# A change to a kernel

A Trainium2 kernel in raw Bass. Each change is traced through the code before it is run; then its result is given, and at the end why.

## The inputs

From the reference program:

~~~python
D_MODEL = 1024
BATCH = 1
SEQ = 256
DEPTH = 2
DEC_BATCH = 1
DEC_SEQ = 64
PAST_LEN = 128
CHUNK = 64
WINDOW = 128
HEAD_DIM = 64
SWA_HEADS = 8
SWA_KV_HEADS = 2
FOX_HEADS = 8
D_FF = 2816
CONV_W = 3
ROPE_THETA = 10000.0
Q_BLOCK = 128
LN_EPS = 1e-5
NEG = -1e30
ALPHA = (2.0 * DEPTH) ** 0.25
BETA = (8.0 * DEPTH) ** -0.25
SWA_Q = SWA_HEADS * HEAD_DIM
SWA_KV = SWA_KV_HEADS * HEAD_DIM
FOX_W = FOX_HEADS * HEAD_DIM
SIZES = [SWA_Q, SWA_KV, SWA_KV, FOX_W, FOX_W, FOX_W, FOX_HEADS, D_MODEL, D_MODEL]
SPLIT_AT = [int(v) for v in np.cumsum(SIZES)[:-1]]
D_IN = int(sum(SIZES))
V_COLS = [(SWA_Q + SWA_KV, SWA_Q + 2 * SWA_KV), (SWA_Q + 2 * SWA_KV + 2 * FOX_W, SWA_Q + 2 * SWA_KV + 3 * FOX_W)]
SCALE = HEAD_DIM ** -0.5
kernel_name = 'hybrid_swa_sink_fox_convffn_stream_step'
_drawn_inputs = setup_inputs
def setup_inputs(seed: int = 0) -> dict:
    key = jax.random.key(seed)
    ks = jax.random.split(key, 32)
    f32 = jnp.float32
    nrm = lambda k, shape, s: jax.random.normal(k, shape, f32) * s
    swa_rows = min(WINDOW, PAST_LEN)
    col_scale = jnp.ones((D_IN,), f32)
    for lo, hi in V_COLS:
        col_scale = col_scale.at[lo:hi].set(BETA)
    return {
        'x_prompt': nrm(ks[0], (BATCH, SEQ, D_MODEL), 1.0),
        'x_sample': nrm(ks[1], (DEC_BATCH, DEC_SEQ, D_MODEL), 1.0),
        'cache_swa_k': nrm(ks[2], (DEPTH, DEC_BATCH, swa_rows, SWA_KV_HEADS, HEAD_DIM), 1.0),
        'cache_swa_v': nrm(ks[3], (DEPTH, DEC_BATCH, swa_rows, SWA_KV_HEADS, HEAD_DIM), 1.0),
        'cache_fox_k': nrm(ks[4], (DEPTH, DEC_BATCH, PAST_LEN, FOX_HEADS, HEAD_DIM), 1.0),
        'cache_fox_v': nrm(ks[5], (DEPTH, DEC_BATCH, PAST_LEN, FOX_HEADS, HEAD_DIM), 1.0),
        'cache_fox_logf': jax.nn.log_sigmoid(1.0 + nrm(ks[6], (DEPTH, DEC_BATCH, PAST_LEN, FOX_HEADS), 1.0)),
        'state_conv': nrm(ks[7], (DEPTH, DEC_BATCH, CONV_W - 1, D_FF), 1.0),
        'w_in': nrm(ks[8], (DEPTH, D_MODEL, D_IN), D_MODEL ** -0.5) * col_scale,
        'b_f': 1.0 + nrm(ks[9], (DEPTH, FOX_HEADS), 0.1),
        'attn_sink': nrm(ks[10], (DEPTH, SWA_HEADS), 0.1),
        'w_pa': nrm(ks[11], (DEPTH, SWA_Q, D_MODEL), SWA_Q ** -0.5),
        'w_pb': nrm(ks[12], (DEPTH, FOX_W, D_MODEL), FOX_W ** -0.5),
        'w_o': nrm(ks[13], (DEPTH, D_MODEL, D_MODEL), D_MODEL ** -0.5) * BETA,
        'ln1_g': 1.0 + nrm(ks[14], (DEPTH, D_MODEL), 0.02),
        'ln1_b': nrm(ks[15], (DEPTH, D_MODEL), 0.02),
        'w_gate': nrm(ks[16], (DEPTH, D_MODEL, D_FF), D_MODEL ** -0.5),
        'w_up': nrm(ks[17], (DEPTH, D_MODEL, D_FF), D_MODEL ** -0.5) * BETA,
        'conv_w': nrm(ks[18], (DEPTH, CONV_W, D_FF), CONV_W ** -0.5),
        'conv_b': nrm(ks[19], (DEPTH, D_FF), 0.01),
        'w_down': nrm(ks[20], (DEPTH, D_FF, D_MODEL), D_FF ** -0.5) * BETA,
        'ln2_g': 1.0 + nrm(ks[21], (DEPTH, D_MODEL), 0.02),
        'ln2_b': nrm(ks[22], (DEPTH, D_MODEL), 0.02),
    }
def setup_inputs(seed=0):
    import zlib
    import numpy as np
    out = dict(_drawn_inputs(seed))
    spreads = {}
    factors = {'cache_fox_k': 4.098,
     'cache_fox_v': 2.743,
     'cache_fox_logf': 8.0,
     'state_conv': 3.173,
     'attn_sink': 64.0,
     'conv_b': 35.562}
    for name, (base, spread) in spreads.items():
        noise = np.random.default_rng([zlib.crc32(name.encode()), seed]).standard_normal(out[name].shape)
        drawn = base * np.exp(spread * noise) if base else spread * noise
        out[name] = __import__('jax').numpy.asarray(drawn.astype(out[name].dtype))
    for name, factor in factors.items():
        out[name] = (out[name] * factor).astype(out[name].dtype)
    return out
~~~

## The kernel

This version passes the check below. Parts that the changes do not touch are left out, as marked.

~~~python
from contextlib import ExitStack
import numpy as np
import concourse.bass as bass
from concourse import mybir
P = 128
F32, F32R, BF16 = mybir.dt.float32, mybir.dt.float32r, mybir.dt.bfloat16
ALU = mybir.AluOpType
ACT = mybir.ActivationFunctionType
AX = mybir.AxisListType
DM, TP, TS, DEPTH, PAST = 1024, 256, 64, 2, 128
HD, DFF, CONV = 64, 2816, 3
CHUNK = 64
ALPHA = (2.0 * DEPTH) ** 0.25
SCALE = HD ** -0.5
# ... lines 15 to 17 left out
TOK = TP + TS
KC = DM // P
FT = DFF // P
KEYS = TOK + PAST
KV = 10
NH = 8
PAIRS = 8
C_QA, C_KA, C_VA, C_QB, C_KB, C_VB, C_F, C_GA, C_GB = 0, 512, 640, 768, 1280, 1792, 2304, 2312, 3336
P_STATE, P_CW, P_CB = 0, 2 * FT, 5 * FT
P_LN1G = 6 * FT
P_LN1B, P_LN2G, P_LN2B = P_LN1G + KC, P_LN1G + 2 * KC, P_LN1G + 3 * KC
P_ALL = P_LN1G + 4 * KC
ROWS_A = 5 * FT
ROWS_B = P_ALL - ROWS_A
CF_ID, CF_ROT, CF_MEAN, CF_COS, CF_SIN = 0, 128, 256, 384, 384 + TOK
CF_ALL = CF_SIN + TOK
CB_ID, CB_FOX, CB_SWA, CB_SMP, CB_SEL, CB_SELS = 0, 128, 512, 896, 1088, 1088 + NH * P
CB_ALL = CB_SELS + 4 * P
SLOTS = 4
# ... lines 37 to 50 left out
UNITS = unit_list()
# ... lines 52 to 54 left out
AT = {u[:2] + ((u[2],) if u[0] == "down" else ()): n for n, u in enumerate(UNITS) if u}
# ... lines 56 to 58 left out
def credit(u):
    n = 1
    while u + n < NU and UNITS[u + n] is None:
# ... lines 62 to 64 left out
for _u in UNITS:
    if _u is None:
        continue
    if _u[0] == "pab":
        TILES += [("pa", _u[1]), ("pb", _u[1])]
    elif _u[0] != "down" or _u[2] == 0:
        TILES.append(_u[:2])
NT = len(TILES)
TILE = {t: n for n, t in enumerate(TILES)}
BY_SCALAR = ("forget", "ka", "va", "qa", "kb", "vb", "qb", "ga", "gb", "gate")
COPIED = {t: n + 1 for n, t in enumerate([t for t in TILES if t[0] in BY_SCALAR])}
N_COPIED = len(COPIED)
def last_unit(tile):
    kind, i = tile
    return AT[("pab", i)] if kind in ("pa", "pb") else AT[("down", i, 2)] if kind == "down" else AT[tile]
SCHEDULE = {}
def at_unit(u, *step):
    SCHEDULE.setdefault(u, []).append(step)
TOP = -1
# ... lines 84 to 90 stand in the diff
at_unit(5, "logft", 0)
at_unit(5, "kv", 0)
at_unit(5, "kv", 1)
at_unit(6, "rope", 3)
at_unit(7, "rope", 4)
for _t in range(8):
    at_unit(9 + _t + (_t >= 4), "kv", 2 + _t)
for _p in range(PAIRS):
    _a = 8 + 3 * _p
    at_unit(_a, "scores", _p)
    at_unit(_a + 1, "soften", _p)
    at_unit(_a + 2, "turn", _p)
    at_unit(_a + 4, "values", _p)
at_unit(AT[("wo", 1)], "shift", 0)
at_unit(AT[("down", 1, 2)], "shift", 1)
NORM_UNITS = [AT[("wo", KC - 1)], AT[("down", KC - 1, 2)]]
at_unit(NORM_UNITS[0], "norm", 0)
at_unit(NORM_UNITS[1], "norm", 1)
at_unit(AT[("down", 0, 1)], "tails", 0)
USES = []
# ... lines 111 to 125 stand in the diff
STORES_KV = 8
def constants():
    f = np.zeros((P, CF_ALL), np.float32)
    f[:, CF_ID:CF_ID + P] = np.eye(P)
    for m in range(P):
        f[m + 32 if m % 64 < 32 else m - 32, CF_ROT + m] = -1.0 if m % 64 < 32 else 1.0
    f[:, CF_MEAN:CF_MEAN + P] = 1.0 / DM
# ... lines 133 to 157 left out
def build(nc, A, O):
    (y_prompt, y_sample, p_swa_k, p_swa_v, p_fox_k, p_fox_v, p_logf, p_conv,
     s_swa_k, s_swa_v, s_fox_k, s_fox_v, s_logf, s_conv) = O
    with ExitStack() as ctx:
        def sb(name, shape, dt=F32):
            return ctx.enter_context(nc.sbuf_tensor(name, shape, dt))
        def sem(name):
            return ctx.enter_context(nc.semaphore(name))
# ... lines 166 to 168 left out
        xT = sb("xT", [P, KC, TOK])
        act_hi = sb("act_hi", [P, KC, TOK], F32R)
# ... lines 171 to 173 left out
        def within(name, first, shape, dt=F32):
# ... lines 175 to 183 left out
        gates = sb("gates", [P, 2 * KC, TOK])
# ... lines 185 to 190 left out
        par = sb("par", [P, P_ALL])
# ... lines 192 to 197 left out
        logf = sb("logf", [NH, TOK])
# ... lines 199 to 208 left out
        roped_b = sb("roped_b", [P, TOK])
        probs = sb("probs", [P, 2, 960])
# ... lines 211 to 216 left out
        a_ext = sb("a_ext", [P, 2, EXT])
        conv = sb("conv", [P, 2, EXT - 2])
        hf = stage
        tails = sb("tails", [P, 4 * FT])
# ... lines 221 to 230 stand in the diff
        id32, rot = cf[:, CF_ID:CF_ID + P], cf[:, CF_ROT:CF_ROT + P]
        mean_w = cf[:, CF_MEAN:CF_MEAN + P]
        cos, sin = cf[:, CF_COS:CF_COS + TOK], cf[:, CF_SIN:CF_SIN + TOK]
        id16 = cb[:, CB_ID:CB_ID + P]
        cb_wide = kv[:].rearrange("p a b -> p (a b)")[:, 0:CB_ALL]
        masks_in, masks_ready = sem("masks_in"), sem("masks_ready")
        tables_in = sem("tables_in")
        matrices_in = sem("matrices_in")
        x_in = [sem("x_in0"), sem("x_in1")]
        landed = [sem(f"landed{i}") for i in range(SLOTS)]
        inputs_in = sem("inputs_in")
        hi_made, lo_made = sem("hi_made"), sem("lo_made")
        unit_used = sem("unit_used")
        copied = sem("copied")
        a_gated, b_gated = sem("a_gated"), sem("b_gated")
        spare_done = sem("spare_done")
        cache_turned, logf_turned = sem("cache_turned"), sem("logf_turned")
        params_ready = sem("params_ready")
        x_copied = sem("x_copied")
        x_hi_made, x_split = sem("x_hi_made"), sem("x_split")
        z_ready, log_ready, logf_ready, f_ready = sem("z_ready"), sem("log_ready"), sem("logf_ready"), sem("f_ready")
        roped = sem("roped")
        kv_turned = sem("kv_turned")
        max_ready, exp_done, sink_done, probs_ready = (sem("max_ready"), sem("exp_done"), sem("sink_done"),
                                                       sem("probs_ready"))
        turned_act, turned_dve = sem("turned_act"), sem("turned_dve")
        o_hi_made, o_split = sem("o_hi_made"), sem("o_split")
# ... lines 258 to 264 stand in the diff
                                                           sem("conv_done"))
        gelu_done, h_ready, h_hi_made, h_split = sem("gelu_done"), sem("h_ready"), sem("h_hi_made"), sem("h_split")
        tail_copied, tails_turned = sem("tail_copied"), sem("tails_turned")
        y_copied, y_stored = sem("y_copied"), sem("y_stored")
        rows_free = sem("rows_free")
        kv_stored, logf_stored, conv_stored, stored = (sem("kv_stored"), sem("logf_stored"), sem("conv_stored"),
                                                       sem("stored"))
        set_once = sem("set_once")
        act_chain, dve_chain = sem("act_chain"), sem("dve_chain")
        gate_pass = sem("gate_pass")
        def n(l, k, per):
            return l * per + k
        def unit_n(l, u):
            return l * NU + u
        def released(l, key):
            kind, i = key
            return {"params": (params_ready, n(l, 1, 1)), "cache": (cache_turned, n(l, i + 1, 2)),
                    "rope": (roped, n(l, i + 1, 5)), "logft": (logf_turned, n(l, 1, 1)),
                    "kv": (kv_turned, n(l, i + 1, KV)), "tails": (tails_turned, n(l, 1, 1)),
                    "s0": (exp_done, n(l, 3 * i + 1, 3 * PAIRS)), "s1": (exp_done, n(l, 3 * i + 2, 3 * PAIRS)),
# ... lines 285 to 292 stand in the diff
                return copied, n(l, COPIED[tile], N_COPIED)
            return {"pa": (a_gated, n(l, i + 1, KC)), "pb": (b_gated, n(l, i + 1, KC)),
                    "wo": (r_ready, n(l, i + 1, 2 * KC)), "down": (r_ready, n(l, KC + i + 1, 2 * KC)),
                    "up": (h_ready, n(l, i + 1, FT))}[kind]
        per_slot = [0] * SLOTS
        landed_at = []
        for u in range(NU):
            if UNITS[u]:
                per_slot[u % SLOTS] += 16 * unit_dmas(u)
            landed_at.append(per_slot[u % SLOTS])
        Y_BANKS = bank[4:7] + bank[0:3]
        block = ctx.enter_context(nc.Block())
        def value_stage(i):
            return 1 if i == 1 else i % 2
        def spare(l, key):
            return bank[4 + USE[key] % 4], FIRST + n(l, USE[key] + 1, N_USES)
        def width(u):
            kind, _, c = UNITS[u]
            return (DOWN_CHUNKS[c][1] - DOWN_CHUNKS[c][0] if kind == "down" else KC) * P
        GROUPS = [(0, 0, P), (0, P, TP), (1, 0, P), (1, P, TP), (2, 0, TS + PAST)]
        @block.sync
        def _(sp):
            sp.dma_start(cf[:, 0:CF_COS], A["const_f"][:, 0:CF_COS]).then_inc(matrices_in, 16)
            for half in range(2):
                cols = slice(half * DM // 2, (half + 1) * DM // 2)
# ... lines 318 to 320 left out
            def columns(w, l, c0, width=P):
                return w[l].rearrange("(c p) e -> p c e", p=P)[:, :, c0:c0 + width]
            def small_inputs(l):
                def load(dst, src):
                    sp.dma_start(dst, src).then_inc(inputs_in, 16)
# ... lines 326 to 330 left out
                for k, name in enumerate(("ln1_g", "ln1_b", "ln2_g", "ln2_b")):
# ... lines 332 to 338 left out
            with sp.Fori(0, DEPTH) as l:
                for u in range(NU):
# ... lines 341 to 364 left out
                    else:
                        w, c0 = {"ka": ("w_in", C_KA), "va": ("w_in", C_VA), "kb": ("w_in", C_KB),
# ... lines 367 to 369 left out
                        sp.dma_start(dst, columns(A[w], l, c0 + i * P)).then_inc(landed[slot], 16)
# ... lines 371 to 379 left out
        def _(pool):
# ... lines 381 to 423 left out
        def _(pe):
            def claim(l, key):
                at = USE[key]
                back = at - 4
                while back >= 0 and USES[back] is None:
                    back -= 4
                if back >= 0:
                    pe.wait_ge(*released(l, USES[back]))
                elif at < 3:
                    pe.wait_ge(var_ready, n(l, 2, 2))
                return bank[4 + at % 4]
# ... lines 435 to 439 left out
            def products(out, slot, n_chunks, hi, lo, k0, begin, end, ready=None, c0=0):
                for c in range(n_chunks):
# ... lines 442 to 446 left out
                    mm = pe.matmul(out, wl, hi[:, k0 + c, :], start=False, stop=end and c == n_chunks - 1)
                return mm
            def group(l, u0, count):
# ... lines 450 to 452 left out
                for c in range(KC):
                    pe.wait_ge(x_split, n(l, split_n + c + 1, 2 * KC))
                    for k, out in enumerate(outs):
                        mm = products(out, (u0 + k) % SLOTS, 1, act_hi, act_lo, c, c == 0, c == KC - 1, c0=c)
                        if c == KC - 1:
                            mm.then_inc(unit_used, 1)
            def unit(l, u):
# ... lines 460 to 468 left out
                if kind == "pab":
                    for part, k0 in (("pa", 0), ("pb", 4)):
                        out = claim_tile(l, (part, i))
                        mm = products(out[:, 0:TOK], slot, 4, o_hi, o_lo, k0, True, True, ready, c0=k0)
                elif kind == "down":
                    k0, k1 = DOWN_CHUNKS[c]
                    out = claim_tile(l, ("down", i)) if c == 0 else bank[TILE[("down", i)] % 4]
                    mm = products(out[:, 0:TOK], slot, k1 - k0, h_hi, h_lo, k0, c == 0, c == 2, ready)
                else:
                    out = claim_tile(l, (kind, i))
                    mm = products(out[:, 0:TOK], slot, KC, act_hi, act_lo, 0, True, True, ready)
                mm.then_inc(unit_used, credit(u))
            def done(mm):
                mm.then_inc(spare_done, 1)
# ... lines 483 to 489 left out
            def step(l, kind, i):
# ... lines 491 to 494 left out
                elif kind == "cache" and i == 0:
                    pe.wait_ge(inputs_in, 16 * n(l, LANDED_INPUTS, LANDED_INPUTS))
                    b = claim(l, ("cache", 0))
                    for t in range(4):
                        mm = turned(b[:, t * P:(t + 1) * P], kcache[:, (t + 1) * P:(t + 2) * P])
# ... lines 500 to 504 left out
                elif kind == "rope":
                    b = claim(l, ("rope", i))
                    src = ("ka", 0) if i == 0 else ("qa", i - 1)
                    pe.wait_ge(copied, n(l, COPIED[src], N_COPIED))
                    x = stage[:, 0, :] if i == 0 else qT[:, i - 1, :]
                    done(pe.matmul(b[:, 0:TOK], rot, x, start=True, stop=True))
                elif kind == "logft":
# ... lines 512 to 514 left out
                    for t in range(3):
                        w = P if t < 2 else TS
                        mm = turned(b[0:w, t * NH:(t + 1) * NH], logf[:, t * P:t * P + w])
                    done(mm)
                elif kind == "kv":
                    b = claim(l, ("kv", i))
                    if i == 0:
                        pe.wait_ge(roped, n(l, 1, 5))
                        src = kT[:, 0, :]
                    else:
                        pe.wait_ge(copied, n(l, COPIED[KV_TILES[i]], N_COPIED))
                        src = kT[:, i - 1, :] if 2 <= i < 6 else stage[:, value_stage(i), :]
                    for t in range(3):
                        w = P if t < 2 else TS
                        mm = turned(b[0:w, t * P:(t + 1) * P], src[:, t * P:t * P + w])
                    done(mm)
                elif kind == "scores":
                    scores(l, i)
                elif kind == "turn":
                    pe.wait_ge(probs_ready, n(l, i + 1, PAIRS))
                    pr = probs[:, i % 2, :]
                    for hd in range(2):
                        b = claim(l, (f"t{hd}", i))
                        for k in range(3):
                            c0 = 3 * P * hd + k * P
                            mm = turned(b[:, k * P:(k + 1) * P], pr[:, c0:c0 + P])
                        done(mm)
                    b = claim(l, ("t2", i))
                    turned(b[:, 0:P], pr[:, 6 * P + TS:6 * P + TS + PAST])
                    done(turned(b[0:TS, P:2 * P], pr[:, 6 * P:6 * P + TS]))
                elif kind == "values":
                    values(l, i)
                elif kind == "shift":
                    pe.wait_ge(r_ready, n(l, KC * i + 1, 2 * KC))
                    b = claim(l, ("shift", i))
# ... lines 550 to 576 stand in the diff
                    done(turned(b[0:4 * FT, 0:P], tails[:]))
            def scores(l, p):
                fox = p >= 4
                pe.wait_ge(masks_ready, 1)
# ... lines 581 to 587 left out
                for hd in range(2):
                    b = claim(l, (f"s{hd}", p))
# ... lines 590 to 597 left out
                    done(pe.matmul(b[:, 0:3 * P], id16, cb[:, mask:mask + 3 * P], start=False, stop=True))
                b = claim(l, ("s2", p))
                settled()
                for hd in range(2):
                    rows = slice(hd * HD, (hd + 1) * HD)
                    mm = pe.matmul(b[rows, 0:TS + PAST], qT[rows, p, TP:TOK], k[rows, TP:KEYS],
                                   start=True, stop=not fox)
                if fox:
                    pe.matmul(b[:, 0:TS + PAST], cb[0:72, CB_SELS + (p - 4) * P:CB_SELS + (p - 3) * P],
                              fparts[:, 3 * P:3 * P + TS + PAST], start=False, stop=False)
                    mm = pe.matmul(b[:, 0:TS + PAST], id16, cb[:, CB_SMP:CB_SMP + TS + PAST], start=False, stop=True)
                done(mm)
            def values(l, p):
# ... lines 611 to 617 left out
                for hd in range(2):
# ... lines 619 to 624 left out
                    pe.matmul(b[rows, P:TP], kv[:, 0, v], pt[:, P:2 * P], start=False, stop=False,
                              skip_group_check=True)
                    pe.matmul(b[rows, P:TP], kv[:, 1, v], pt[:, 2 * P:3 * P], start=False, stop=True,
                              skip_group_check=True)
                    pe.matmul(b[rows, TP:TOK], vcache[:, vc], probs_t[:, 2, sample], start=False, stop=False,
                              skip_group_check=True)
                    mm = pe.matmul(b[rows, TP:TOK], kv[0:TS, 2, v],
                                   probs_t[0:TS, 2, P + hd * TS:P + (hd + 1) * TS], start=False, stop=True,
                                   skip_group_check=True)
                done(mm)
            pe.wait_ge(matrices_in, 16)
            for o in range(KC):
# ... lines 637 to 640 left out
                for t in range(3):
                    w = P if t < 2 else TS
                    mm = turned(bank[4 + o % 4][:, t * P:t * P + w], xin[0:w, t, o * P:(o + 1) * P])
# ... lines 644 to 654 left out
            for k in range(6):
                half, t = k // 3, k % 3
                w = P if t < 2 else TS
                for c in range(4):
                    o = 4 * half + c
                    pe.wait_ge(x_split, DEPTH * 2 * KC + o + 1)
                    mm = turned(Y_BANKS[k][0:w, c * P:(c + 1) * P], xT[:, o, t * P:t * P + w])
                done(mm)
        @block.scalar
        def _(act):
            sc = nc.scalar
            chain = [0]
            def link(ins):
                chain[0] += 1
                ins.then_inc(act_chain, 1)
                act.wait_ge(act_chain, chain[0])
            def hi_part(l, u):
                kind, _, c = UNITS[u]
# ... lines 673 to 678 left out
            def tile_wait(l, tile):
                act.wait_ge(unit_used, SLOTS + unit_n(l, last_unit(tile) + 1))
                return bank[TILE[tile] % 4]
            def after(l, u):
                kind, i, c = UNITS[u]
                if kind == "forget":
                    b = tile_wait(l, ("forget", 0))
                    act.wait_ge(inputs_in, 16 * n(l, LANDED_INPUTS, LANDED_INPUTS))
                    sc.activation(fz[:], b[0:NH, 0:TOK], ACT.Identity, bias=b_f[:]).then_inc(copied, 1)
                elif kind in ("qa", "qb"):
                    b = tile_wait(l, (kind, i))
                    sc.activation(qT[:, i + (4 if kind == "qb" else 0), :], b[:, 0:TOK], ACT.Copy,
                                  scale=SCALE).then_inc(copied, 1)
                elif kind == "kb":
                    b = tile_wait(l, (kind, i))
                    sc.copy(kT[:, 1 + i, 0:TOK], b[:, 0:TOK]).then_inc(copied, 1)
                elif kind in ("ka", "va", "vb"):
                    b = tile_wait(l, (kind, i))
                    k = 0 if kind == "ka" else value_stage(1 if kind == "va" else 6 + i)
                    if kind == "vb":
                        back = ("kv", 6 + i - 2) if i >= 2 else ("kv", 1)
                        act.wait_ge(spare_done, spare(l, back)[1])
                        act.wait_ge(roped, n(l, 1, 5))
                    sc.copy(stage[:, k, :], b[:, 0:TOK]).then_inc(copied, 1)
                elif kind in ("ga", "gb"):
# ... lines 704 to 712 stand in the diff
                    if i >= 2:
                        act.wait_ge(conv_done, n(l, i - 1, FT))
                    sc.copy(e[:, 2:2 + TP], b[:, 0:TP])
                    sc.copy(e[:, 4 + TP:4 + TOK], b[:, TP:TOK]).then_inc(copied, 1)
# ... lines 717 to 719 left out
                    sc.activation(conv[:, i % 2, :], e[:, 2:4 + TOK], ACT.Identity,
                                  bias=par[:, P_CB + i:P_CB + i + 1],
                                  scale=par[:, P_CW + 2 * FT + i:P_CW + 2 * FT + i + 1]).then_inc(conv_begun, 1)
                    if i > 0:
                        h_part(l, i - 1)
                elif kind == "up":
                    act.wait_ge(conv_done, n(l, i + 1, FT))
                    sc.activation(conv[:, i % 2, :], conv[:, i % 2, :], ACT.Gelu_apprx_tanh).then_inc(gelu_done, 1)
                elif kind == "down" and i == 0 and c == 0:
# ... lines 729 to 734 stand in the diff
                        act.wait_ge(shifted, n(l, norm + 1, 2))
                    else:
                        act.wait_ge(r_ready, n(l, KC * norm + k + 1, 2 * KC))
                    sc.activation(gates[:, KC + k, :], gates[:, k, :], ACT.Square).then_inc(squared, 1)
            def h_part(l, j):
# ... lines 740 to 742 left out
                sc.copy(h_hi[:, j, :], hf[:, j % 2, :]).then_inc(h_hi_made, 1)
            def step(l, kind, i):
                if kind == "logf":
                    act.wait_ge(copied, n(l, COPIED[("forget", 0)], N_COPIED))
                    link(sc.activation(fe[:], fz[:], ACT.Abs))
                    link(sc.activation(fe[:], fe[:], ACT.Exp, scale=-1.0))
                    sc.activation(fe[:], fe[:], ACT.Ln, bias=1.0).then_inc(log_ready, 1)
                elif kind == "scores":
                    pr = probs[:, i % 2, :]
                    for g, (key, c0, w) in enumerate(GROUPS):
                        b, v = spare(l, (f"s{key}", i))
                        src = b[:, c0:c0 + w]
                        if g == 0:
                            act.wait_ge(max_ready, n(l, i + 1, PAIRS))
                            if i >= 2:
                                act.wait_ge(spare_done, spare(l, ("t2", i - 2))[1])
                        at = 3 * P * key + c0
# ... lines 760 to 763 left out
                    if i < 4:
                        sc.activation(sink_e[:, i, :], sink_e[:, i, :], ACT.Exp).then_inc(sink_done, 1)
                elif kind == "turn":
                    if i > 0:
                        act.wait_ge(spare_done, spare(l, ("o", i - 1))[1])
                    b, v = spare(l, ("t0", i))
                    act.wait_ge(spare_done, v)
                    sc.copy(probs_t[:, 0, :], b[:, 0:3 * P]).then_inc(turned_act, 1)
                    b, v = spare(l, ("t2", i))
                    act.wait_ge(spare_done, v)
                    sc.copy(probs_t[:, 2, 0:P], b[:, 0:P])
                    sc.copy(probs_t[0:TS, 2, P:2 * P], b[0:TS, P:2 * P]).then_inc(turned_act, 1)
                elif kind == "values":
                    b, v = spare(l, ("o", i))
                    act.wait_ge(spare_done, v)
                    sc.copy(o_hi[:, i, :], b[:, 0:TOK]).then_inc(o_hi_made, 1)
                elif kind == "shift":
                    b, v = spare(l, ("shift", i))
                    act.wait_ge(spare_done, v)
                    sc.activation(shift, b[:, 0:TOK], ACT.Copy, scale=float(KC)).then_inc(shift_ready, 1)
                    sc.activation(warm[:], eps_t[:], ACT.Sqrt)
# ... lines 785 to 797 stand in the diff
            act.wait_ge(set_once, 4)
            for o in range(KC):
                act.wait_ge(x_copied, o + 1)
                sc.copy(act_hi[:, o, :], xT[:, o, :]).then_inc(x_hi_made, 1)
            for u in range(AHEAD):
                hi_part(0, u)
            with act.Fori(0, DEPTH) as l:
# ... lines 805 to 809 left out
                    step(l, kind, i)
                for u in range(NU):
                    if u + AHEAD >= NU:
                        with act.If(l < DEPTH - 1):
# ... lines 814 to 819 stand in the diff
                        step(l, kind, i)
        @block.vector
        def _(dve):
            ve = nc.vector
            chain = [0]
            def link(ins):
                chain[0] += 1
                ins.then_inc(dve_chain, 1)
                dve.wait_ge(dve_chain, chain[0])
            def lo_part(l, u):
# ... lines 830 to 833 left out
                ve.tensor_tensor(w_lo[:, slot, :, :].rearrange("p c e -> p (c e)")[:, 0:w], raw[:, slot, 0:w],
                                 hi.bitcast(F32), ALU.subtract).then_inc(lo_made, credit(u))
            def tile_wait(l, tile):
                dve.wait_ge(unit_used, SLOTS + unit_n(l, last_unit(tile) + 1))
                return bank[TILE[tile] % 4]
            def after(l, u):
                kind, i, c = UNITS[u]
                if kind == "pab":
                    b = tile_wait(l, ("pa", i))
                    dve.wait_ge(copied, n(l, COPIED[("gb", i)], N_COPIED))
                    ma, g = merged_a[:, i % 2, :], gates[:, i, :]
                    if i >= 2:
                        dve.wait_ge(m_split, n(l, i - 1, KC))
                    ve.scalar_tensor_tensor(ma, g, 1.0, b[:, 0:TOK], ALU.add, ALU.mult).then_inc(a_gated, 1)
                    b = tile_wait(l, ("pb", i))
                    gb = gates[:, KC + i, :]
                    ve.scalar_tensor_tensor(gb, gb, 1.0, b[:, 0:TOK], ALU.add, ALU.mult).then_inc(b_gated, 1)
                    dve.wait_ge(b_gated, n(l, i + 1, KC))
# ... lines 852 to 859 stand in the diff
                    e, cv = a_ext[:, i % 2, :], conv[:, i % 2, :]
                    if i == 0:
                        history(l, 0)
                    if i + 1 < FT:
# ... lines 864 to 868 left out
                    link(ve.scalar_tensor_tensor(cv, e[:, 1:3 + TOK], par[:, P_CW + FT + i:P_CW + FT + i + 1], cv,
                                                 ALU.mult, ALU.add))
                    ve.scalar_tensor_tensor(cv, e[:, 0:2 + TOK], par[:, P_CW + i:P_CW + i + 1], cv, ALU.mult,
                                            ALU.add).then_inc(conv_done, 1)
                    if i > 0:
                        h_part(l, i - 1)
                elif kind == "up":
# ... lines 876 to 880 left out
                    ve.tensor_tensor(h[:, 0:TP], cv[:, 0:TP], b[:, 0:TP], ALU.mult)
                    ve.tensor_tensor(h[:, TP:TOK], cv[:, TP + 2:TOK + 2], b[:, TP:TOK],
                                     ALU.mult).then_inc(h_ready, 1)
                elif kind == "down" and i == 0 and c == 0:
                    h_part(l, FT - 1)
            def merged_lo(l, i):
                dve.wait_ge(m_hi_made, n(l, i + 1, KC))
                ve.scalar_tensor_tensor(act_lo[:, i, :], merged_a[:, i % 2, :], 0.5, act_hi[:, i, :].bitcast(F32),
                                        ALU.mult, ALU.subtract).then_inc(m_split, 1)
            def norm_tile(l, kind, norm, o):
                b = tile_wait(l, (kind, o))
                if o < FROM_SHIFTED:
                    ve.scalar_tensor_tensor(gates[:, o, :], xT[:, o, :], ALPHA, b[:, 0:TOK], ALU.mult,
                                            ALU.add).then_inc(r_ready, 1)
                else:
                    ve.tensor_tensor(gates[:, o, :], gates[:, o, :], b[:, 0:TOK], ALU.add).then_inc(r_ready, 1)
                if o == FROM_SHIFTED - 1:
                    dve.wait_ge(shift_ready, n(l, norm + 1, 2))
                    dve.wait_ge(r_ready, n(l, KC * norm + o + 1, 2 * KC))
                    first = gates[:, 0:FROM_SHIFTED, :]
                    ve.tensor_tensor(first, first, shift.unsqueeze(1).to_broadcast([P, FROM_SHIFTED, TOK]),
                                     ALU.subtract).then_inc(shifted, 1)
# ... lines 903 to 905 left out
                for k in {3: (1,), 4: (2, 3), 5: (4,), 6: (5, 6)}.get(o, ()):
                    dve.wait_ge(squared, n(l, KC * norm + k + 1, 2 * KC))
                    if k >= FROM_SHIFTED:
                        dve.wait_ge(r_ready, n(l, KC * norm + k + 1, 2 * KC))
                    ve.tensor_tensor(sum_q, gates[:, 0, :] if k == 1 else sum_q, gates[:, k, :], ALU.add)
                    ins = ve.tensor_tensor(sum_sq, gates[:, KC, :] if k == 1 else sum_sq, gates[:, KC + k, :], ALU.add)
# ... lines 912 to 921 left out
            def h_part(l, j):
                dve.wait_ge(h_hi_made, n(l, j + 1, FT))
                ve.tensor_tensor(h_lo[:, j, :], hf[:, j % 2, :], h_hi[:, j, :].bitcast(F32),
                                 ALU.subtract).then_inc(h_split, 1)
            def step(l, kind, i):
                if kind == "params":
                    b, v = spare(l, ("params", 0))
                    dve.wait_ge(spare_done, v)
                    ve.tensor_copy(par[:], b[:, 0:P_ALL]).then_inc(params_ready, 1)
# ... lines 931 to 933 left out
                    link(ve.tensor_copy(sink5[64:P, :, 4], sinks[64:P, 4:8]))
                    dve.wait_ge(params_ready, n(l, 1, 1))
                elif kind == "cache" and i == 0:
                    b, v = spare(l, ("cache", 0))
                    dve.wait_ge(spare_done, v)
                    ve.tensor_copy(kT[:, 1:5, TOK:KEYS],
                                   b[:, 0:4 * P].rearrange("p (t c) -> p t c", t=4)).then_inc(cache_turned, 1)
                elif kind == "cache":
                    b, v = spare(l, ("cache", 1))
                    dve.wait_ge(spare_done, v)
                    ve.tensor_copy(kT[:, 0, TOK:KEYS], b[:, 0:P])
                    ve.tensor_copy(logf_c[:], b[0:NH, P:2 * P]).then_inc(cache_turned, 1)
                    dve.wait_ge(cache_turned, n(l, 2, 2))
# ... lines 947 to 952 stand in the diff
                    link(ve.tensor_tensor_scan(fsum[:, cache0:NF], ones8[:, 0:PAST], logf_c[:], 0.0, ALU.mult,
                                               ALU.add))
# ... lines 955 to 960 stand in the diff
                    ve.tensor_copy(fparts[32:32 + NH, :], fmid[:])
                    link(ve.tensor_tensor(fres[:], fres[:], fmid[:], ALU.subtract))
                    ve.tensor_copy(fparts[64:64 + NH, :], fres[:]).then_inc(f_ready, 1)
                elif kind == "logft":
                    b, v = spare(l, ("logft", 0))
                    dve.wait_ge(spare_done, v)
# ... lines 967 to 969 left out
                elif kind == "rope":
                    x = stage[:, 0, :] if i == 0 else qT[:, i - 1, :]
                    out = kT[:, 0, 0:TOK] if i == 0 else qT[:, i - 1, :]
                    b, v = spare(l, ("rope", i))
                    dve.wait_ge(spare_done, v)
# ... lines 975 to 977 left out
                    ve.tensor_tensor(roped_b[:], sin, b[:, 0:TOK], ALU.mult)
                    link(ve.tensor_tensor(roped_a[:], x, cos, ALU.mult))
                    ve.tensor_tensor(out, roped_a[:], roped_b[:], ALU.add).then_inc(roped, 1)
                elif kind == "kv":
                    b, v = spare(l, ("kv", i))
                    dve.wait_ge(spare_done, v)
# ... lines 984 to 987 left out
                elif kind == "scores":
                    for g, (key, c0, w) in enumerate(GROUPS):
                        b, v = spare(l, (f"s{key}", i))
                        if g in (0, 2, 4):
                            dve.wait_ge(spare_done, v)
                        ins = ve.tensor_reduce(nmax[:, i, g:g + 1], b[:, c0:c0 + w], AX.X, ALU.max, negate=True)
                    if i < 4:
                        link(ins)
                        link(ve.scalar_tensor_tensor(nmax[:, i, :], sink5[:, i, :], -1.0, nmax[:, i, :], ALU.mult,
                                                     ALU.min))
                        ins = ve.tensor_tensor(sink_e[:, i, :], sink5[:, i, :], nmax[:, i, :], ALU.add)
                    ins.then_inc(max_ready, 1)
                elif kind == "soften":
                    dve.wait_ge(exp_done, n(l, 3 * i + 3, 3 * PAIRS))
                    if i < 4:
                        dve.wait_ge(sink_done, n(l, i + 1, 4))
                        link(ve.tensor_tensor(den[:, i, :], den[:, i, :], sink_e[:, i, :], ALU.add))
                    link(ve.reciprocal(rden[:, i, :], den[:, i, :]))
                    for g, (key, c0, w) in enumerate(GROUPS):
                        pr = probs[:, i % 2, 3 * P * key + c0:3 * P * key + c0 + w]
                        ins = ve.tensor_scalar(pr, pr, rden[:, i, g:g + 1], None, ALU.mult)
                    ins.then_inc(probs_ready, 1)
                elif kind == "turn":
                    if i > 0:
                        dve.wait_ge(spare_done, spare(l, ("o", i - 1))[1])
                    b, v = spare(l, ("t1", i))
                    dve.wait_ge(spare_done, v)
                    ve.tensor_copy(probs_t[:, 1, :], b[:, 0:3 * P]).then_inc(turned_dve, 1)
                elif kind == "values":
                    b, v = spare(l, ("o", i))
                    dve.wait_ge(o_hi_made, n(l, i + 1, PAIRS))
# ... lines 1019 to 1051 stand in the diff
                    b, v = spare(l, ("tails", 0))
                    dve.wait_ge(spare_done, v)
                    dve.wait_ge(rows_free, n(l, 1, 1))
                    ve.tensor_copy(tails_t[:], b[0:4 * FT, 0:P]).then_inc(tails_turned, 1)
# ... lines 1056 to 1062 left out
            ve.memset(eps_t[:], EPS).then_inc(set_once, 1)
            for o in range(KC):
                dve.wait_ge(spare_done, o + 1)
                ve.tensor_copy(xT[:, o, :], bank[4 + o % 4][:, 0:TOK]).then_inc(x_copied, 1)
            dve.wait_ge(x_copied, KC)
            dve.sem_inc(var_ready, 2)
            for o in range(KC):
                dve.wait_ge(x_hi_made, o + 1)
                ve.tensor_tensor(act_lo[:, o, :], xT[:, o, :], act_hi[:, o, :].bitcast(F32),
                                 ALU.subtract).then_inc(x_split, 1)
            for u in range(AHEAD):
                lo_part(0, u)
            with dve.Fori(0, DEPTH) as l:
                dve.wait_ge(x_split, KC * (2 * l + 1))
                dve.sem_inc(gate_pass, 1)
                dve.sem_clear(dve_chain)
                chain[0] = 0
# ... lines 1080 to 1085 stand in the diff
                        with dve.If(l < DEPTH - 1):
                            lo_part(l + 1, u + AHEAD - NU)
                    elif UNITS[u + AHEAD] and u not in NORM_UNITS:
                        lo_part(l, u + AHEAD)
# ... lines 1090 to 1093 left out
                    for kind, i in SCHEDULE.get(u, []):
                        step(l, kind, i)
            for k in range(6):
                half, t = k // 3, k % 3
                w = P if t < 2 else TS
                dve.wait_ge(spare_done, FIRST + DEPTH * N_USES + k + 1)
                ve.tensor_copy(xin[0:w, t, half * DM // 2:(half + 1) * DM // 2], Y_BANKS[k][0:w, :]).then_inc(y_copied, 1)
OUTS = [(1, TP, DM), (1, TS, DM),
# ... lines 1102 to 1105 left out
def kernel(**inputs):
# ... lines 1107 to 1115 left out
    for k, shape in enumerate(OUTS):
        O.append(nc.dram_tensor(f"out_{k}", shape, F32, kind="ExternalOutput").ap())
# ... lines 1118 to 1120 left out
~~~

## The check

Each version is built for the chip and then run in the instruction-level simulator with its race detector on. The run must end, and the outputs must be finite and agree with the reference within bounds. A version can fail by a data race, a semaphore race, a deadlock, NaN or inf, wrong values, a read of memory that it has not written, or a refusal by the build. The simulator fills memory that was never written with NaN and refuses most reads of bytes that still belong to an earlier tile.

## Change 1, to the kernel above

~~~diff
--- before.py
+++ after.py
@@ -84,7 +84,9 @@
 at_unit(TOP, "cache", 0)
 at_unit(TOP, "cache", 1)
 at_unit(TOP, "params", 0)
-at_unit(1, "logf", 0)
+at_unit(3, "logf", 0)
+at_unit(8, "sums", 0)
+at_unit(10, "sums", 1)
 at_unit(3, "rope", 0)
 at_unit(4, "rope", 1)
 at_unit(5, "rope", 2)
@@ -111,15 +113,15 @@
 for _u in range(TOP, NU):
     for _s, _i in SCHEDULE.get(_u, []):
         if (_s, _i) == ("norm", 1):
-            while len(USES) % 4 != 1:
+            while len(USES) % 4 != 3:
                 USES.append(None)
-        USES += [(k, _i) for k in {"logf": (), "soften": (), "scores": ("s0", "s1", "s2"), "turn": ("t0", "t1", "t2"),
-                                   "values": ("o",), "norm": ("stats", "mean", "rstd")}.get(_s, (_s,))]
+        USES += [(k, _i) for k in {"logf": (), "sums": (), "soften": (), "scores": ("s0", "s1", "s2"), "turn": ("t0", "t1", "t2"),
+                                   "values": ("o",), "norm": ("mean", "square")}.get(_s, (_s,))]
 N_USES = len(USES)
-NORM_TILES = [(0, 0, P), (P, P, TOK - 2 * P), (TOK - P, TOK - P, P)]
 FROM_SHIFTED = 3
 FIRST = KC
-assert len(USES) % 4 == 0
+while len(USES) % 4:
+    USES.append(None)
 USE = {u: n for n, u in enumerate(USES) if u}
 KV_TILES = [("ka", 0), ("va", 0)] + [("kb", t) for t in range(4)] + [("vb", t) for t in range(4)]
 LANDED_INPUTS = 14
@@ -221,10 +223,8 @@
         tails_t = sb("tails_t", [4 * FT, P])
         merged_a = probs_t[:].rearrange("p a b -> p (a b)")[:, 0:2 * TOK].rearrange("p (a b) -> p a b", a=2)
         vectors = probs[:].rearrange("p a b -> p (a b)").rearrange("p (k t) -> p k t", t=TOK)
-        shift, sum_q, sum_sq, mean_q = [vectors[:, k, :] for k in range(4)]
-        diagonal = probs[:].rearrange("p a b -> p (a b)")[:, 4 * TOK:4 * TOK + TOK]
-        moments, mean_sq, spread, rstd = (sb("moments", [P, 6]), sb("mean_sq", [P, 3]), sb("spread", [P, 3]),
-                                          sb("rstd", [P, 3]))
+        shift, sum_q, sum_sq, mean_q, mean_sq, spread = [vectors[:, k, :] for k in range(6)]
+        rstd = roped_b
         eps_t, warm = sb("eps_t", [P, 1]), sb("warm", [P, 1])
         xin = gates[:].rearrange("p a b -> p (a b)")[:, 0:3 * DM].rearrange("p (t d) -> p t d", t=3)
         bank = [ctx.enter_context(nc.psum_tensor(f"bank{i}", [P, 512], F32)) for i in range(8)]
@@ -258,7 +258,7 @@
         m_ready, m_hi_made, m_split = sem("m_ready"), sem("m_hi_made"), sem("m_split")
         r_ready, shift_ready, shifted, squared = sem("r_ready"), sem("shift_ready"), sem("shifted"), sem("squared")
         summed, mean_copied, var_ready = sem("summed"), sem("mean_copied"), sem("var_ready")
-        diagonal_ready = sem("diagonal_ready")
+        mean_squared = sem("mean_squared")
         centred = sem("centred")
         spread_ready, scaled = sem("spread_ready"), sem("scaled")
         history_set, gate_copied, conv_begun, conv_done = (sem("history_set"), sem("gate_copied"), sem("conv_begun"),
@@ -285,8 +285,7 @@
                     "s2": (exp_done, n(l, 3 * i + 3, 3 * PAIRS)), "t0": (turned_act, n(l, 2 * i + 1, 2 * PAIRS)),
                     "t1": (turned_dve, n(l, i + 1, PAIRS)), "t2": (turned_act, n(l, 2 * i + 2, 2 * PAIRS)),
                     "o": (o_split, n(l, i + 1, PAIRS) + 1), "shift": (shift_ready, n(l, i + 1, 2)),
-                    "mean": (mean_copied, n(l, i + 1, 2)), "stats": (var_ready, n(l, i + 1, 2) + 2),
-                    "rstd": (scaled, n(l, KC * i + KC, 2 * KC))}[kind]
+                    "mean": (mean_copied, n(l, i + 1, 2)), "square": (var_ready, n(l, i + 1, 2) + 2)}[kind]
         def tile_released(l, tile):
             kind, i = tile
             if kind in BY_SCALAR:
@@ -550,27 +549,14 @@
                     done(pe.matmul(b[:, 0:TOK], mean_w, gates[:, 0, :], start=True, stop=True))
                 elif kind == "norm":
                     pe.wait_ge(summed, n(l, i + 1, 2))
-                    stats = claim(l, ("stats", i))
                     mean = claim(l, ("mean", i))[:, 0:TOK]
-                    def by_token(src, c0, first=False):
-                        for k, (t0, _, _) in enumerate(NORM_TILES):
-                            mm = pe.matmul(stats[:, c0 + k:c0 + k + 1], src[:, t0:t0 + P], mean_w[:, 0:1],
-                                           start=first and k == 0, stop=False, skip_group_check=True)
-                        return mm
-                    by_token(sum_q, 0, first=True)
-                    by_token(sum_sq, 3)
+                    square = claim(l, ("square", i))[:, 0:TOK]
                     pe.matmul(mean, mean_w, sum_q, start=True, stop=False)
-                    q, sq = gates[:, KC - 1, :], gates[:, 2 * KC - 1, :]
+                    pe.matmul(square, mean_w, sum_sq, start=True, stop=False)
                     pe.wait_ge(r_ready, n(l, KC * i + KC, 2 * KC))
-                    by_token(q, 0)
+                    done(pe.matmul(mean, mean_w, gates[:, KC - 1, :], start=False, stop=True))
                     pe.wait_ge(squared, n(l, KC * i + KC, 2 * KC))
-                    done(by_token(sq, 3))
-                    done(pe.matmul(mean, mean_w, q, start=False, stop=True))
-                    b = claim(l, ("rstd", i))
-                    for k, (_, c0, w) in enumerate(NORM_TILES):
-                        pe.wait_ge(diagonal_ready, n(l, 3 * i + k + 1, 6))
-                        mm = pe.matmul(b[:, c0:c0 + w], mean_w, diagonal[:, c0:c0 + w], start=True, stop=True)
-                    done(mm)
+                    done(pe.matmul(square, mean_w, gates[:, 2 * KC - 1, :], start=False, stop=True))
                 elif kind == "tails":
                     pe.wait_ge(tail_copied, n(l, 2 * FT, 2 * FT))
                     b = claim(l, ("tails", 0))
@@ -704,9 +690,6 @@
                     b = tile_wait(l, (kind, i))
                     sc.activation(gates[:, i + (KC if kind == "gb" else 0), :], b[:, 0:TOK], ACT.Tanh,
                                   scale=0.5).then_inc(copied, 1)
-                elif kind == "pab":
-                    act.wait_ge(m_ready, n(l, i + 1, KC))
-                    sc.activation(act_hi[:, i, :], merged_a[:, i % 2, :], ACT.Copy, scale=0.5).then_inc(m_hi_made, 1)
                 elif kind == "gate":
                     b = tile_wait(l, ("gate", i))
                     e = a_ext[:, i % 2, :]
@@ -729,6 +712,9 @@
                     h_part(l, FT - 1)
                 elif kind == "wo" or (kind == "down" and c == 2):
                     square(l, 0 if kind == "wo" else 1, i)
+            def merged_hi(l, i):
+                act.wait_ge(m_ready, n(l, i + 1, KC))
+                sc.activation(act_hi[:, i, :], merged_a[:, i % 2, :], ACT.Copy, scale=0.5).then_inc(m_hi_made, 1)
             def square(l, norm, o):
                 for k in range(FROM_SHIFTED) if o == FROM_SHIFTED - 1 else (o,) if o >= FROM_SHIFTED else ():
                     if k < FROM_SHIFTED:
@@ -785,13 +771,14 @@
                 elif kind == "norm":
                     b, v = spare(l, ("mean", i))
                     act.wait_ge(spare_done, v)
+                    sc.activation(mean_sq, b[:, 0:TOK], ACT.Square).then_inc(mean_squared, 1)
                     sc.copy(mean_q, b[:, 0:TOK]).then_inc(mean_copied, 1)
                     act.wait_ge(var_ready, n(l, i + 1, 2) + 2)
-                    sc.activation(spread[:], spread[:], ACT.Sqrt, bias=eps_t[:]).then_inc(spread_ready, 1)
+                    sc.activation(spread, spread, ACT.Sqrt, bias=eps_t[:]).then_inc(spread_ready, 1)
                     g0, b0 = (P_LN1G, P_LN1B) if i == 0 else (P_LN2G, P_LN2B)
                     for o in range(KC):
                         act.wait_ge(scaled, n(l, KC * i + o + 1, 2 * KC))
-                        for out in (xT[:, o, :], act_hi[:, o, :]):
+                        for out in (xT[:, o, :], act_hi[:, o, :])[o == 0:]:
                             ins = sc.activation(out, gates[:, KC + o, :], ACT.Identity,
                                                 bias=par[:, b0 + o:b0 + o + 1], scale=par[:, g0 + o:g0 + o + 1])
                         ins.then_inc(x_hi_made, 1)
@@ -814,6 +801,8 @@
                             hi_part(l + 1, u + AHEAD - NU)
                     elif UNITS[u + AHEAD]:
                         hi_part(l, u + AHEAD)
+                    if AT[("pab", 0)] < u <= AT[("wo", 0)]:
+                        merged_hi(l, u - 1 - AT[("pab", 0)])
                     if UNITS[u]:
                         after(l, u)
                     for kind, i in SCHEDULE.get(u, []):
@@ -852,8 +841,6 @@
                     ve.tensor_tensor(ma, ma, gb, ALU.add).then_inc(m_ready, 1)
                     if i > 0:
                         merged_lo(l, i - 1)
-                    if i == KC - 1:
-                        merged_lo(l, i)
                 elif kind == "wo" or (kind == "down" and c == 2):
                     norm_tile(l, kind, 0 if kind == "wo" else 1, i)
                 elif kind == "gate":
@@ -947,6 +934,7 @@
                 elif kind == "logf":
                     dve.wait_ge(log_ready, n(l, 1, 1))
                     ve.scalar_tensor_tensor(logf[:], fz[:], 0.0, fe[:], ALU.min, ALU.subtract).then_inc(logf_ready, 1)
+                elif kind == "sums" and i == 0:
                     dve.wait_ge(logf_ready, n(l, 1, 1))
                     cache0 = P + TOK
                     link(ve.tensor_tensor_scan(fsum[:, P:P + TP], ones8[:], logf[:, 0:TP], 0.0, ALU.mult, ALU.add))
@@ -955,6 +943,7 @@
                     link(ve.tensor_tensor_scan(fsum[:, P + TP:cache0], ones8[:, 0:TS], logf[:, TP:TOK],
                                                fsum[:, NF - 1:NF], ALU.mult, ALU.add))
                     link(ve.tensor_copy(fsum[:, 0:P], fsum[:, P:2 * P]))
+                elif kind == "sums":
                     link(ve.tensor_scalar(fparts[0:NH, :], fsum[:], -1.0, None, ALU.mult))
                     link(ve.scalar_tensor_tensor(fres[:], fsum[:], -1.0, fparts[0:NH, :], ALU.mult, ALU.subtract))
                     link(ve.tensor_copy(fmid[:], fres[:]))
@@ -1019,33 +1008,32 @@
                     ve.tensor_tensor(o_lo[:, i, :], b[:, 0:TOK], o_hi[:, i, :].bitcast(F32),
                                      ALU.subtract).then_inc(o_split, 1)
                 elif kind == "norm":
-                    b, v = spare(l, ("stats", i))
+                    dve.wait_ge(mean_squared, n(l, i + 1, 2))
+                    b, v = spare(l, ("square", i))
                     dve.wait_ge(spare_done, v)
-                    link(ve.tensor_copy(moments[:], b[:, 0:6]))
-                    link(ve.tensor_tensor(mean_sq[:], moments[:, 0:3], moments[:, 0:3], ALU.mult))
-                    ve.tensor_tensor(spread[:], moments[:, 3:6], mean_sq[:], ALU.subtract).then_inc(var_ready, 1)
+                    ve.tensor_tensor(spread, b[:, 0:TOK], mean_sq, ALU.subtract).then_inc(var_ready, 1)
                     def centre(o):
                         ve.tensor_tensor(gates[:, o, :], gates[:, o, :], mean_q, ALU.subtract).then_inc(centred, 1)
-                    dve.wait_ge(spread_ready, n(l, i + 1, 2))
-                    link(ve.reciprocal(rstd[:], spread[:]))
-                    for k, (_, c0, w) in enumerate(NORM_TILES):
-                        ve.tensor_scalar(diagonal[:, c0:c0 + w], id32[:, 0:w], rstd[:, k:k + 1], float(DM), ALU.mult,
-                                         ALU.mult).then_inc(diagonal_ready, 1)
                     dve.wait_ge(mean_copied, n(l, i + 1, 2))
                     centre(0)
-                    centre(1)
-                    b, v = spare(l, ("rstd", i))
-                    dve.wait_ge(spare_done, v)
+                    dve.wait_ge(spread_ready, n(l, i + 1, 2))
+                    link(ve.reciprocal(rstd[:], spread))
+                    g0, b0 = (P_LN1G, P_LN1B) if i == 0 else (P_LN2G, P_LN2B)
                     def lo(o):
                         dve.wait_ge(x_hi_made, KC + n(l, KC * i + o + 1, 2 * KC))
                         ve.tensor_tensor(act_lo[:, o, :], xT[:, o, :], act_hi[:, o, :].bitcast(F32),
                                          ALU.subtract).then_inc(x_split, 1)
                     for o in range(KC):
                         dve.wait_ge(centred, n(l, KC * i + o + 1, 2 * KC))
-                        ve.tensor_tensor(gates[:, KC + o, :], gates[:, o, :], b[:, 0:TOK], ALU.mult).then_inc(scaled, 1)
-                        if o + 2 < KC:
-                            centre(o + 2)
-                        if o > 0:
+                        ve.tensor_tensor(gates[:, KC + o, :], gates[:, o, :], rstd[:], ALU.mult).then_inc(scaled, 1)
+                        if o == 0:
+                            dve.wait_ge(scaled, n(l, KC * i + 1, 2 * KC))
+                            link(ve.tensor_scalar(xT[:, 0, :], gates[:, KC, :], par[:, g0:g0 + 1], par[:, b0:b0 + 1],
+                                                  ALU.mult, ALU.add))
+                            lo(0)
+                        if o + 1 < KC:
+                            centre(o + 1)
+                        if o > 1:
                             lo(o - 1)
                     lo(KC - 1)
                 elif kind == "tails":
@@ -1080,6 +1068,8 @@
                 for kind, i in SCHEDULE[TOP]:
                     step(l, kind, i)
                 for u in range(NU):
+                    if u == AT[("wo", 0)]:
+                        merged_lo(l, KC - 1)
                     if u == NORM_UNITS[1]:
                         after(l, u)
                     if u + AHEAD >= NU:
~~~

### Trace

1. Hunks in order.
   - Schedule: "logf" moves from unit 1 to 3; "sums" 0 and 1 are added at units 8 and 10.
   - `USES`: pad target 1 becomes 3; norm claims `("mean","square")`; `N_USES` is taken before a trailing pad; `NORM_TILES` goes.
   - Buffers: `mean_sq, spread` become vectors 4 and 5 of `probs`; `rstd = roped_b`.
   - Semaphores: `diagonal_ready` goes, `mean_squared` comes.
   - `released`: "square" uses `var_ready`.
   - PE norm: two accumulated fp32 groups in two banks.
   - ACT: the `pab` branch becomes `merged_hi`; norm gains a Square; tile 0 writes only `act_hi`.
   - ACT loop calls `merged_hi` one unit late.
   - DVE: `merged_lo(KC-1)` moves to the start of unit `wo 0`; logf is split; the norm is rewritten.

2. Uses by hand: cache 0, cache 1 and params take 0-2; ropes 3-7; logft 8; kv 9-18; eight pairs of seven 19-74; shift 0 is 75; mean 0 and square 0 are 76, 77; tails 78; shift 1 is 79. Length 80 is padded with None at 80-82, then mean 1 is 83 (bank 7) and square 1 is 84 (bank 4). `N_USES` is 85; the trailing pad reaches 88 and no printed line counts it. In the old text norm took three, length 81 already met `% 4 == 1`, and there was no None.

3. Does `spare_done` reach the thresholds past the Nones? `spare` gives mean 1 of layer 0 the value 8+84=92, while real uses by then number 82, or 90 with FIRST. Three increments must be supplied for entries 80-82. `done` adds one per use, and the lines after it (483 to 489) and the PE loop (644 to 654) are left out. The printed `claim` skips None and `N_USES` counts None, so the scheme provides for pads; whether the counter is advanced is decided by left-out lines. This remains the open item.

4. Bank reuse. Mean 1 (83) looks back to 79, shift 1, released by `shift_ready`. Square 1 (84) looks to 80, None, then 76, mean 0, released by `mean_copied` at n(l,1,2). Next layer, uses 0-2 wait `var_ready` at 2l+2: layer 1 waits 4, which is 2 preset plus norms 0 and 1. Square in bank 4 is covered, since its DVE read carries that increment. Bank 7 is first used by rope 0 (use 3) with no wait in `claim`. ACT reads bank 7 twice, and `var_ready` covers only the Square. Is the copy covered? Rope 0 waits `copied` for ka of the new layer, which needs PE products on `x_split` of that layer; those follow `dve.wait_ge(mean_copied, ...)` before `centre(0)`. Ordered.

5. PE norm. `mean_w` is 1/1024 everywhere, so the groups give the mean and mean square on all partitions. `sum_q` and `sum_sq` hold tiles 0-6 and the closing matmuls add tile 7 after `r_ready` and `squared`. Each output is 320 fp32, 1280 bytes, in one bank. The groups are in separate banks, so one group's start cannot clear the other's written bits, as the Trainium skill's PSUM page requires.

6. Vectors: 6 times 320 is 1920, exactly the 2 by 960 of `probs`. `mean_sq` is written by ACT after `spare_done` of mean; DVE reads it after `mean_squared`. ACT takes Sqrt of `spread` after `var_ready` n(l,i+1,2)+2, so 3 and 4 in layer 0. DVE reads it after `spread_ready`. DVE's subtract has one PSUM input. Next-layer exp writes to `probs` follow ACT's `scaled` waits, which follow the reciprocal and `centre` reads.

7. `rstd` in `roped_b`: a [P,320] tile whose printed uses are all DVE. The last rope reads it before `roped`, long before the norm; the reciprocal is linked before the first multiply. The next rope's overwrite comes after those reads on the same queue and after the waits on `x_hi_made`, which follow `scaled`. No exposed read.

8. DVE tile loop. o=0: `centred` 1, multiply, wait `scaled` 1, linked `tensor_scalar` to `xT[:, 0, :]`, `lo(0)`, `centre(1)`. o=1: multiply, `centre(2)`, no `lo`. o=2: `centre(3)`, `lo(1)`. o=7: `lo(6)`, then `lo(7)`. Each tile is split once, in order. ACT's slice `[o == 0:]` keeps only `act_hi` for o=0, so `xT` tile 0 has one writer. `lo(0)` waits `x_hi_made` 8+1, which ACT raises after `scaled` 1, so there is no cycle. Both pointer scalars are fp32 columns of `par`, and `g0, b0` match ACT's.

9. Overwrites of `gates`: `centre(0)` follows the mean matmul through `mean_copied`. The write to `gates[:, KC + o, :]` follows the square group's `spare_done`, which required every ACT square tile PE or DVE consumed. DVE's extra read of `gates[:, KC, :]` is linked, so next-layer Tanh, reached through `x_split`, cannot overtake it.

10. Merge shift. With the eight pab units directly before wo 0, ACT does `merged_hi(0)` at pab 1 and `merged_hi(7)` at wo 0. DVE at pab i≥2 waits m_split i-1, already given by `merged_lo(i-2)` in the previous unit; then `merged_lo(i-1)` meets ACT's call in the same unit. Could `hi_part(wo 0 + AHEAD)` block before `merged_hi(7)`? Only if it needs unit wo 0 to have been used, that is AHEAD equal to SLOTS 4; AHEAD and the unit list are left out. With a smaller lead it needs at most pab 7, which does not depend on merged tile 7. `act_hi` overwrites come later than before, still after `m_ready`.

11. Forget sums. ACT and DVE do logf at unit 3, before PE's logft at 5. `sums` 0 waits `logf_ready` and reads `logf_c` turned at TOP; its last copy is linked before `sums` 1 reads `fsum`. `f_ready` rises at unit 10, while fox scores start at pair 4, unit 20. "sums" maps to no uses, and PE and ACT steps named "sums" match no printed branch, which is harmless.

12. Weighing: data order, banks, values and operands close on printed lines. What remains is a possible hang from the three interior Nones or from AHEAD, each resting on left-out lines; the None-skipping loop in `claim` suits this layout. The riskiest new access is bank 7's reuse by rope 0, closed by the `x_split` chain behind `mean_copied`. The forecast is a pass, with deadlock as the main alternative.

Verdict before the run: it passes the check (chance of passing: 75 in 100).

### Result

The version deadlocked.

~~~text
DeadlockException: Deadlock detected!
simulate(): machine quiescent with 25 timeline(s) still parked — deadlock:
  core 0 I-1172: parked on SemWait { wait: SyncWait { sync_type: semaphore, id: 119, ant_name: Some("logf_turned"), wait_mode: sem_ge_reg, wait_value: None, wait_reg: Some("Pool_tmp_1169") }, receive_overhead_ns: 8 }
  core 0 I-1276: parked on SemWait { wait: SyncWait { sync_type: semaphore, id: 147, ant_name: Some("var_ready"), wait_mode: sem_ge_reg, wait_value: None, wait_reg: Some("PE_tmp_1273") }, receive_overhead_ns: 29 }
  core 0 I-203: parked on SemWait { wait: SyncWait { sync_type: semaphore, id: 112, ant_name: Some("lo_made"), wait_mode: sem_ge_reg, wait_value: None, wait_reg: Some("SP_tmp_200") }, receive_overhead_ns: 0 }
  core 0 I-6983: parked on SemWait { wait: SyncWait { sync_type: semaphore, id: 117, ant_name: Some("spare_done"), wait_mode: sem_ge_reg, wait_value: None, wait_reg: Some("Activation_tmp_6980") }, receive_overhead_ns: 8 }
[cut]
~~~

## Trying a fix

The cut message shows PE parked on `var_ready`, Activation on `spare_done`, SP on `lo_made` and Pool on `logf_turned`. The change's pad target 3 puts None at 80 to 82 in `USES`, so `spare` asks for 8 + 84 = 92 for mean 1. Until then `done` has run 80 times: 88, then 89 and 90 for mean 1 and square 1. ACT likely waits there, so `mean_squared` never rises and DVE cannot raise `var_ready` to 4, which PE's first claim of layer 1 needs. The pad must stay: without it mean 1 sits in bank 4, where `var_ready` does not cover ACT's copy before cache 0 writes. With the thresholds kept, the repair must supply three increments after earlier waits. One PE increment keeps every threshold built on `USE` or `N_USES`, 85 per layer, unchanged.

~~~diff
--- before.py
+++ after.py
@@ -551,4 +551,6 @@
                     pe.wait_ge(summed, n(l, i + 1, 2))
                     mean = claim(l, ("mean", i))[:, 0:TOK]
+                    if i == 1:
+                        pe.sem_inc(spare_done, USES[:N_USES].count(None))
                     square = claim(l, ("square", i))[:, 0:TOK]
                     pe.matmul(mean, mean_w, sum_q, start=True, stop=False)
~~~

Before mean 1 the count becomes 88 + 3 = 91, then 92 and 93, matching `spare`; a layer adds 85, so layer 1 and the output copies line up too. The increment stands behind `summed` and `shift_ready`, hence behind the waits on tails and shift 1 and the increments they counted, so no early pass is expected. The remaining risk is a fault of the second norm or layer 1 that the hang hid, or a pad increment already standing in a left-out line. Chance of passing: 83 in 100.

The patched version passed the check.

The pass confirms that three missing increments on `spare_done` held the version up and that no second fault hid behind them. It does not prove the case for keeping the pad, since no run removed it, and the patched version was not run on a chip. The patch cures the fault and gives up nothing of the change. It serves pads before norm 1 alone; a pad before another use would need its own increment.

## Why change 1 failed

The deciding rule is arithmetic in the code: a wait for a value above all that the increments reach never passes. Before the change the norm took three uses, so the list reached length 81 with `% 4 == 1` already met and held no empty entry; slot index and completion count agreed. A chip would hang too; the Trainium skill's hang guide lists unsatisfiable semaphore waits as a cause.

The trace in hindsight. Step 3 found the gap, "the value 8+84=92, while real uses by then number 82, or 90 with FIRST", then left it open: "the printed `claim` skips None and `N_USES` counts None, so the scheme provides for pads". Its 82 already counts square 1; through mean 1 the count is 81, or 89, which is the three short that it names. It then left the matter to unprinted lines. The printed lines gave no sign of an increment for a pad: `claim` only chooses a bank and a wait, and `done` increments once per matmul handed to it. Step 2 had already noted that the old list held no None, so no earlier pass vouched for pads. Step 12 then named this as a hang risk and still forecast a pass.

Step 2 also misordered uses. `logft`, `kv` 0 and `kv` 1 stand at unit 5, ahead of ropes 3 and 4, so `logft` is 6 and those ropes are 9 and 10; later `kv` uses mix with the pairs. The totals hold. The `AHEAD` worry of steps 10 and 12 is not the fault: the patched version keeps those lines and passes.

To carry over. When a change puts empty entries into a slot list that also numbers semaphore waits, count the real increments up to the first wait after them and compare with its value. A slot index and a completion count agree only while no entry is empty, or while each empty entry has been given an increment of its own before the waits that count it.
